# A change to a kernel

A Trainium2 kernel in raw Bass. Each change is traced through the code before it is run; then its result is given, and at the end why.

## The inputs

From the reference program:

~~~python
D_MODEL = 1024
BATCH = 1
SEQ = 1024
DEPTH = 1
DEC_BATCH = 8
DEC_SEQ = 1
PAST_LEN = 2048
PAGE_SIZE = 128
HEADS_A = 16
KV_HEADS_A = 4
GROUP_A = HEADS_A // KV_HEADS_A
HEAD_DIM_A = D_MODEL // HEADS_A
WINDOW = 128
HEADS_B = 4
DK_B = D_MODEL // 2 // HEADS_B
DV_B = D_MODEL // HEADS_B
GATE_RANK = 16
GATE_TEMP = 16.0
GLA_CHUNK = 64
PEER_HEADS = 8
N_KEYS = 128
N_EXPERTS = N_KEYS * N_KEYS
PEER_TOPK = 16
PEER_DKEY = 256
PEER_DHALF = PEER_DKEY // 2
PEER_BLOCK = 256
EPS = 1e-6
COLS = (HEADS_A * HEAD_DIM_A, KV_HEADS_A * HEAD_DIM_A, KV_HEADS_A * HEAD_DIM_A,
        HEADS_B * DK_B, HEADS_B * DK_B, HEADS_B * DV_B, HEADS_B * DV_B,
        GATE_RANK, D_MODEL, D_MODEL)
IN_COLS = sum(COLS)
kernel_name = "hybrid_swa_gla_peer_step"
_drawn_inputs = setup_inputs
def setup_inputs(seed: int = 0) -> dict:
    key = jax.random.key(seed)
    ks = jax.random.split(key, 20)
    f32 = jnp.float32
    nrm = lambda k, shape, scale: jax.random.normal(k, shape, f32) * scale
    return {
        "x_prompt": nrm(ks[0], (BATCH, SEQ, D_MODEL), 1.0),
        "x_sample": nrm(ks[1], (DEC_BATCH, DEC_SEQ, D_MODEL), 1.0),
        "cache_k_win": nrm(ks[2], (DEPTH, DEC_BATCH, WINDOW, KV_HEADS_A, HEAD_DIM_A), 1.0),
        "cache_v_win": nrm(ks[3], (DEPTH, DEC_BATCH, WINDOW, KV_HEADS_A, HEAD_DIM_A), 1.0),
        "state_gla": nrm(ks[4], (DEPTH, DEC_BATCH, HEADS_B, DK_B, DV_B), 1.0),
        "norm1_g": 1.0 + nrm(ks[5], (DEPTH, D_MODEL), 0.05),
        "w_in": nrm(ks[6], (DEPTH, D_MODEL, IN_COLS), D_MODEL ** -0.5),
        "w_gla_gate": nrm(ks[7], (DEPTH, GATE_RANK, HEADS_B * DK_B), GATE_RANK ** -0.5),
        "b_gla_gate": nrm(ks[8], (DEPTH, HEADS_B * DK_B), 0.1),
        "attn_sinks": nrm(ks[9], (DEPTH, HEADS_A), 0.5),
        "gla_norm_g": 1.0 + nrm(ks[10], (DEPTH, DV_B), 0.05),
        "w_out": nrm(ks[11], (DEPTH, D_MODEL, D_MODEL), D_MODEL ** -0.5),
        "norm2_g": 1.0 + nrm(ks[12], (DEPTH, D_MODEL), 0.05),
        "peer_wq": nrm(ks[13], (DEPTH, D_MODEL, PEER_HEADS * PEER_DKEY), D_MODEL ** -0.5),
        "peer_subkeys": nrm(ks[14], (DEPTH, PEER_HEADS, 2, N_KEYS, PEER_DHALF), PEER_DHALF ** -0.5),
        "peer_u": nrm(ks[15], (DEPTH, N_EXPERTS, D_MODEL), D_MODEL ** -0.5),
        "peer_v": nrm(ks[16], (DEPTH, N_EXPERTS, D_MODEL), 0.5),
        "final_norm_g": 1.0 + nrm(ks[17], (D_MODEL,), 0.05),
    }
def setup_inputs(seed=0):
    import zlib
    import numpy as np
    out = dict(_drawn_inputs(seed))
    spreads = {}
    factors = {}
    for name, (base, spread) in spreads.items():
        noise = np.random.default_rng([zlib.crc32(name.encode()), seed]).standard_normal(out[name].shape)
        drawn = base * np.exp(spread * noise) if base else spread * noise
        out[name] = __import__('jax').numpy.asarray(drawn.astype(out[name].dtype))
    for name, factor in factors.items():
        out[name] = (out[name] * factor).astype(out[name].dtype)
    return out
~~~

## The kernel

This version passes the check below. Parts that the changes do not touch are left out, as marked.

~~~python
import numpy as np
import concourse.bass as bass
from concourse import mybir
from contextlib import ExitStack
P = 128
D = 1024
KC = D // P
SEQ = 1024
NS = 8
TILES = SEQ // P
CH = (2, 2, 2, 2)
NCH = len(CH)
TM = max(CH)
SC = 2
ST = TM
FIRST = [sum(CH[:c]) for c in range(NCH)]
CM = TM * P
HA, KVH, HD, W = 16, 4, 64, 128
HB, DK, DV = 4, 128, 256
RANK = 16
GATE_TEMP = 16.0
EPS = 1e-6
PH, NK, TOPK = 8, 128, 16
PAIRS = PH * TOPK
NEAR = 4
CANDS = NEAR * TOPK + (TOPK - NEAR) * NEAR
HC = 2 * PH
UC = 256
LV = 7
# ... lines 30 to 32 left out
         + [("wo", i) for i in range(4)] + [("wq", i) for i in range(8)])
NU = len(UNITS)
# ... lines 35 to 50 stand in the diff
GAPS = 9
S0 = 4
TAIL = 6
SEGS = list(range(XS + 1)) + ["S"] + list(range(XS + 1, TILES))
SEG_ITEMS = [NS if s == "S" else PAIRS for s in SEGS]
SEG_QUAD = [sum(SEG_ITEMS[:i]) // 2 for i in range(len(SEGS))]
# ... lines 57 to 101 stand in the diff
    c = np.zeros((P, C_END), np.float32)
    i = np.arange(P)
# ... lines 104 to 119 stand in the diff
    def at(self, key):
        return self.keys[key]
    def did(self, key):
        self.n += 1
        assert self.keys[key] == self.n, (key, self.keys[key], self.n)
        return 1
# ... lines 126 to 129 left out
def gla_units(c):
    return [(h, t, n) for h in range(HB) for t, n, R in pair_jobs(c) if R == P]
# ... lines 132 to 134 left out
def mixer_order(c):
    NQ = 4 * CH[c]
    at, A, B = [("at", n) for n in range(NQ + 2)], [("factors", n) for n in range(len(gla_units(c)))], [("gla", n) for n in range(len(gla_units(c)))]
    if c == SC:
        at = [at[0]] + [x for n in range(1, NQ + 2) for x in (at[n], ("sat", n - 1))]
# ... lines 140 to 159 left out
def marks(c):
    if c == 0:
        return {k: 0 for k, _ in stages(c)}
    lo = 0 if c == 1 else SEG_STEP[SEG_OF[FIRST[c - 1]]] - MARGIN
    hi = SEG_STEP[SEG_OF[FIRST[c]]] - MARGIN
    total, done, out = sum(w for _, w in stages(c)), 0, {}
# ... lines 166 to 172 left out
def rows_by_pe():
    rate = [1.0] * QUADS
    for c in range(1, NCH):
        last = None
        for (key, _) in stages(c):
            if last:
# ... lines 179 to 184 stand in the diff
        rows.append(max(0, min(2, int(debt + 0.5))))
        debt -= rows[-1]
# ... lines 187 to 193 left out
    kind, u = UNITS[i]
# ... lines 195 to 201 left out
def psum_jobs():
    jobs = []
    for c in range(NCH):
        NQ = 4 * CH[c]
# ... lines 206 to 250 left out
        for kind in ("rb", "gb"):
# ... lines 252 to 265 left out
def build(nc, a, o):
    fp32, u32, bf16 = mybir.dt.float32, mybir.dt.uint32, mybir.dt.bfloat16
# ... lines 268 to 270 left out
    with ctx:
        def sb(name, shape, dt=fp32):
            return ctx.enter_context(nc.sbuf_tensor(name, shape, dt))
        def sem(name):
            return ctx.enter_context(nc.semaphore(name))
        cst = sb("cst", [P, C_END])
        oab = sb("oab", [P, (TM + 1) * D])
        vgb = sb("vgb", [P, (TM + 1) * D])
        nTb = sb("nTb", [P, KC * (CM + NS)])
        arena = sb("arena", [P, max(8 * CM + 2048, 4096 + 256)])
        kaT = sb("kaT", [P, 2, P + CM])
        va = sb("va", [P, 1 + TM, KVH * HD])
        qkb = sb("qkb", [P, 2 * HB * CM])
        bTb = sb("bTb", [P, max(HB * CM, 2048)])
        wring = sb("wring", [P, WR, KC, UC])
        Pbb = sb("Pbb", [P, 2 * 4 * 256])
# ... lines 287 to 304 stand in the diff
        nsinkP = sb("nsinkP", [P, 1])
        fmS = sb("fmS", [P, FMB, NS])
        qz = sb("qz", [P, HB, NS, NS])
        st1 = sb("st1", [P, 1 + TM])
        rs1 = sb("rs1", [P, 1 + TM])
        stO = sb("stO", [P, 1 + TM, HB])
# ... lines 311 to 318 left out
        epst = sb("epst", [P, 1])
        yS = sb("yS", [P, HB, NS])
# ... lines 321 to 330 stand in the diff
        diag = sb("diag", [P, DIAGS, P])
        dg = sb("dg", [P, 2, GROUP])
        ag = sb("ag", [P, 2, GROUP])
        wgt = sb("wgt", [P, 2, GROUP])
        ixS = sb("ixS", [P, NS], u32)
        gT = sb("gT", [P, NS])
        wzS = sb("wzS", [P, NS * NS])
# ... lines 338 to 345 stand in the diff
        oa = oab[:, :].rearrange("p (t d) -> p t d", t=TM + 1)
        vog = vgb[:, :].rearrange("p (t d) -> p t d", t=TM + 1)
# ... lines 348 to 353 stand in the diff
            a0 = ringb if together(c) else arena
            gates0 = 5 * D if together(c) else 0
            Y = a0[:, gates0:gates0 + HB * CM].rearrange("p (h t) -> p h t", h=HB)
# ... lines 357 to 363 stand in the diff
        ogS = Pbb[0:NS, 0:D]
# ... lines 365 to 371 stand in the diff
        Pb = Pbb[:, :].rearrange("p (n i s) -> p n i s", n=2, i=4)
        vS = bTb[:, 0:2048].rearrange("p (b c) -> p b c", b=NS)
# ... lines 374 to 377 left out
        by_head = lambda x: x.rearrange("p (h k) -> p h k", h=PH)
# ... lines 379 to 389 stand in the diff
        jobs = psum_jobs()
        full = Signal(sem("full"), [k for k, _ in jobs])
# ... lines 392 to 396 left out
        def room(pe, key):
            n = number[key] - BANKS
            if n >= 0:
                before = jobs[n][0]
                pe.wait_ge(evac[owner[before]].sem, evac[owner[before]].at(before))
            return B(key)
        def emptied(eng, key):
            eng.wait_ge(evac[owner[key]].sem, evac[owner[key]].at(key))
# ... lines 405 to 420 left out
        d_out = sem("d_out")
# ... lines 422 to 438 left out
        e_ready = Signal(sem("e_ready"), gk)
# ... lines 440 to 456 left out
        ex_ready = Signal(sem("ex_ready"), both)
# ... lines 458 to 465 stand in the diff
        d_h = [sem(f"d_h{i}") for i in range(2)]
        d_y = [sem(f"d_y{i}") for i in range(2)]
# ... lines 468 to 539 stand in the diff
            g.memset(stO[:, :, :], 1.0)
# ... lines 541 to 544 left out
            g.memset(epst[:, :], EPS)
# ... lines 546 to 552 stand in the diff
                if LOAD_AT[n] == q:
# ... lines 554 to 556 left out
                    if SEGS[i] == "S":
                        sp.wait_ge(d_ns, stored(SC))
                        sp.dma_start(n2t[:, n % 2, :], o["n2"][SEQ + k].partition_broadcast(P)).then_inc(d_n2[n % 2], 16)
                    else:
# ... lines 561 to 567 stand in the diff
                        sp.wait_ge(d_hs, stored(SC))
                        sp.dma_start(acc[0:NS, i % 2, :], o["h"][SEQ:SEQ + NS, :]).then_inc(d_h[i % 2], 16)
                    else:
                        sp.wait_ge(d_hs, stored(tile_at(s)[0]))
                        sp.dma_start(acc[:, i % 2, :], o["h"][s * P:(s + 1) * P, :]).then_inc(d_h[i % 2], 16)
                if STORE_AT[i] == q:
                    sp.wait_ge(y_out, i + 1)
                    if s == "S":
                        sp.dma_start(o["ys"], acc[0:NS, i % 2, :]).then_inc(d_y[i % 2], 16)
                    else:
                        sp.dma_start(o["yp"][s * P:(s + 1) * P, :], sums_of(i)).then_inc(d_y[i % 2], 16)
        def sp_program(sp):
# ... lines 580 to 584 left out
            def load_x(c):
                sp.dma_start(oa[:, 0:CH[c], :], a["xp"][FIRST[c] * P:(FIRST[c] + CH[c]) * P, :].rearrange("(t p) d -> p t d", p=P))\
                    .then_inc(d_x[c], 16)
                if c == SC:
                    sp.dma_start(oa[0:NS, ST, :], a["xs"]).then_inc(d_x[c], 16)
# ... lines 590 to 595 stand in the diff
                for i, (kind, u) in enumerate(UNITS):
# ... lines 597 to 599 left out
                    if n >= WR:
                        last = unit_end(c, i - WR) if i >= WR else unit_end(c - 1, NU + i - WR)
                        sp.wait_ge(full.sem, full.at(last))
                    sp.dma_start(wring[:, n % WR, :, :].rearrange("p k c -> p (k c)"), a["w"][i]).then_inc(d_w[n % WR], 16)
# ... lines 604 to 622 left out
                    if (kind, u) == ("rb", 1) and c == SC:
                        emptied(sp, ("st", c, NG - 1, gla_units(c)[-1][2] - 1))
                        sp.wait_ge(full.sem, full.at(("st", c, NG - 1, gla_units(c)[-1][2] - 1)))
                        for b in range(NS):
                            if b >= S0:
                                quads(MARKS[c][("sgla", b - S0 + 1)])
                                sp.wait_ge(full.sem, full.at(("ogS", b - S0, 1)))
                                sp.dma_start(o["ss"][b - S0].rearrange("h p d -> p h d"), s0[b % S0]).then_inc(d_st[b % S0], 16)
                                sp.wait_ge(d_st[b % S0], 16 * (b // S0))
                            sp.dma_start(s0[b % S0], a["s0"][b].rearrange("h p d -> p h d")).then_inc(d_s0[b % S0], 16)
                        for b in range(NS - S0, NS):
                            quads(MARKS[c][("sgla", b + 1)])
                            sp.wait_ge(s0n.sem, s0n.at(b))
                            sp.dma_start(o["ss"][b].rearrange("h p d -> p h d"), s0[b % S0]).then_inc(d_st[b % S0], 16)
# ... lines 637 to 643 stand in the diff
                        sp.dma_start(o["kp"], kwin).then_inc(d_out, 16)
                        sp.dma_start(o["vp"], va[:, CH[c], :]).then_inc(d_out, 16)
                        sp.dma_start(o["sp"].rearrange("h p d -> p h d"), state[:, :, :]).then_inc(d_out, 16)
                    if (kind, u) == ("wo", 0):
# ... lines 648 to 651 left out
                        if c == SC:
                            sp.dma_start(vog[0:NS, ST, :], a["xs"]).then_inc(d_r[c], 16)
                        sp.dma_start(g2b, a["g2"].partition_broadcast(P)).then_inc(d_g2, 16)
                    if (kind, u) == ("wq", 1) and c < NCH - 1:
                        quads(MARKS[c][("n2", 0)])
                        sp.wait_ge(h_ready.sem, h_ready.at(c))
                        rows = slice(FIRST[c] * P, (FIRST[c] + CH[c]) * P)
# ... lines 659 to 676 left out
            sp.wait_ge(d_out, 16 * N_OUT)
        def pe_quad(pe, q):
            mm = nc.tensor.matmul
            for x in [2 * at + j for at in SUMS[q] for j in range(2)]:
                i, k = ITEMS[x]
                if not by_pe(x):
                    continue
# ... lines 684 to 693 stand in the diff
                    lhs, out = diag[:, diag_number[x] % DIAGS, :], vsum[:, :]
# ... lines 695 to 698 left out
                if x == end:
                    pe.drain()
                    pe.sem_inc(v_done, 1)
        def pe_sample_attention(pe, i):
            mm, tr = nc.tensor.matmul, nc.tensor.transpose
            if i == 0:
                pe.wait_ge(knew, 1)
                ps = room(pe, ("sS",))
                for half in range(2):
                    lo = half * 64
# ... lines 709 to 730 left out
                last.then_inc(full.sem, full.did(("sO",)))
# ... lines 732 to 761 left out
        def pe_program(pe):
# ... lines 763 to 793 left out
            for c in CC:
                CT, NQ = CH[c] * P, 4 * CH[c]
# ... lines 796 to 820 left out
                def attention(n):
# ... lines 822 to 831 left out
                            last.then_inc(full.sem, full.did(("S", c, n, g)))
# ... lines 833 to 844 left out
                    if n >= 2:
# ... lines 846 to 856 left out
                        last.then_inc(full.sem, full.did(("O", c, m)))
# ... lines 858 to 865 stand in the diff
                            last = tr(ps[:, Q * P:(Q + 1) * P], kaT[:, Q, CT:CT + P], ident)
                        last.then_inc(full.sem, full.did(("kwin",)))
# ... lines 868 to 874 left out
                            .then_inc(full.sem, full.did(("gate", c, h)))
# ... lines 876 to 879 left out
                        last.then_inc(full.sem, full.did(("gateS",)))
                before = []
                def recurrence(n):
                    h, t0, nt = gla_units(c)[n]
# ... lines 884 to 914 left out
                            .then_inc(full.sem, full.did(("st", c, n, j)))
# ... lines 916 to 956 left out
                for q in range(HC + 1):
# ... lines 958 to 965 left out
                    if q >= 1:
# ... lines 967 to 971 left out
                        last.then_inc(full.sem, full.did(("s", c, m)))
                if c == SC:
                    for g in range(4):
# ... lines 975 to 977 left out
                        last.then_inc(full.sem, full.did(("sR", g)))
                for i in range(12):
                    beside("rt", i)
# ... lines 981 to 993 stand in the diff
                n, m, at = diag_number[x], group_of(i, k), k % SEG_GSIZE[i]
                act.wait_ge(wgt_ready, m + 1)
# ... lines 996 to 1007 stand in the diff
            quad = [0]
# ... lines 1009 to 1012 left out
            def copy(dst, key, src, scale=1.0):
# ... lines 1014 to 1020 stand in the diff
                key = (kind, c, t, g)
                ps = filled(act, key)
                lo = CH[c] * P if R == NS else t * P
                copy(nT[:, 4 * g:4 * g + 4, lo:lo + R], key, ps[:, 0:4 * R].rearrange("p (k r) -> p k r", k=4))
            def sigmoid(kind, c, u, p):
# ... lines 1026 to 1032 left out
                    .then_inc(sig_ready.sem, sig_ready.did(key))
                act.wait_ge(sig_ready.sem, sig_ready.at(key))
# ... lines 1035 to 1041 stand in the diff
                CT, NQ, units = CH[c] * P, 4 * CH[c], gla_units(c)
                NG = len(units)
                Y, Tt, E, _, E0, _ = recurrence_room(c)
# ... lines 1045 to 1152 left out
                        act.wait_ge(full.sem, full.at(("st", c, n - 1, units[n - 1][2] - 1)))
# ... lines 1154 to 1158 left out
                        act.wait_ge(full.sem, full.at(("st", c, n, j)))
# ... lines 1160 to 1180 left out
                if c == SC:
                    act.drain()
                    for b in range(NS):
# ... lines 1184 to 1188 left out
                        act.sem_inc(s0a.sem, s0a.did(b))
                    beside("sgla", NS)
                    act.wait_ge(og_ready, 1)
                beside("rb", 0)
                emptied(act, ("st", c, NG - 1, units[-1][2] - 1))
# ... lines 1194 to 1200 stand in the diff
                    for u in range(4):
                        beside(kind, u)
# ... lines 1203 to 1226 left out
            for t, R in tiles_of(NCH - 1)[1:]:
                quads(MARKS[NCH - 1][("rt", 11)] + 6)
                route_exp(NCH - 1, t, R)
            quads(QUADS)
# ... lines 1231 to 1240 stand in the diff
                    n2 = n2t[:, n % 2, :]
                    if SEGS[i] == "S" or k == 0:
                        dve.wait_ge(d_n2[n % 2], 16 * (n // 2 + 1))
# ... lines 1244 to 1265 stand in the diff
                if SEG_DONE[i] == q:
                    dve.wait_ge(v_done, i + 1)
# ... lines 1268 to 1271 left out
                    TT(y, vsum[0:R, :], y, ALU.add).then_inc(y_sum, 1)
                if SEG_DONE[i] + 3 == q:
# ... lines 1274 to 1277 left out
                    STT(y, y, f, gfb[0:R, :], ALU.mult, ALU.mult).then_inc(y_out, 1)
            for x in [2 * at + j for at in SUMS[q] for j in range(2)]:
                if by_pe(x):
                    continue
                i, k = ITEMS[x]
# ... lines 1283 to 1293 stand in the diff
            cut = lambda lo, n: small[0:R, lo:lo + n]
            some = lambda lo, n: cut(lo, n * PAIRS).rearrange("p (a h k) -> p a h k", a=n, h=PH)
# ... lines 1296 to 1306 stand in the diff
                   vv[:, :, 0, lo:hi].rearrange("p h (k o) -> p h k o", o=1).broadcast_to((R, PH, n, js)),
                   vv[:, :, 1:2, 0:js].broadcast_to((R, PH, n, js)), ALU.add)
# ... lines 1309 to 1340 left out
            for half in range(2):
# ... lines 1342 to 1347 left out
                dve.drain()
                gap()
# ... lines 1350 to 1356 stand in the diff
            v.tensor_copy(sv, cd[:, :, 0:TOPK]).then_inc(sv_ready.sem, sv_ready.did((c, t)))
            dve.drain()
# ... lines 1359 to 1365 stand in the diff
            dve.drain()
            v.tensor_tensor(sv, sv, gs[0:R, :].rearrange("p (h o) -> p h o", o=1).broadcast_to((R, PH, TOPK)), ALU.mult)
            dve.drain()
        def dve_sample_attention(dve, i):
            v = nc.vector
            TT, TS, STT = v.tensor_tensor, v.tensor_scalar, v.scalar_tensor_tensor
            done = lambda x, key: x.then_inc(evac["sat"].sem, evac["sat"].did(key))
# ... lines 1373 to 1384 left out
            if i == 4:
# ... lines 1386 to 1390 left out
                TS(Ps, Ps, smS[:, 5:6], None, ALU.mult).then_inc(smx.sem, smx.did("p"))
            if i == 5:
                ps = filled(dve, ("sPT",))
# ... lines 1394 to 1400 stand in the diff
                nc.vector.tensor_copy(oa[0:NS, ST, g * 512:(g + 1) * 512], ps[0:NS, :])\
                    .then_inc(evac["sat"].sem, evac["sat"].did(("sOt", g)))
        def dve_sample_gla(dve, beside, gate_a):
            v = nc.vector
            done = lambda x, key: x.then_inc(evac["dve"].sem, evac["dve"].did(key))
# ... lines 1406 to 1408 left out
            dve.sem_inc(outs.sem, outs.did("kSn"))
            for b in range(NS + 1):
# ... lines 1411 to 1413 left out
                if b < NS:
# ... lines 1415 to 1424 left out
                    dve.sem_inc(s0n.sem, s0n.did(b))
# ... lines 1426 to 1432 left out
            v.tensor_copy(vog[0:NS, ST, :], ogS).then_inc(og_ready, 1)
# ... lines 1434 to 1453 stand in the diff
            TT, TS, STT = v.tensor_tensor, v.tensor_scalar, v.scalar_tensor_tensor
            done = lambda x, key: x.then_inc(evac["dve"].sem, evac["dve"].did(key))
# ... lines 1456 to 1460 left out
            dve.wait_ge(init, 1)
# ... lines 1462 to 1467 stand in the diff
                CT, NQ, units = CH[c] * P, 4 * CH[c], gla_units(c)
                NG = len(units)
                Y, Tt, E, Qd, E0, M1 = recurrence_room(c)
# ... lines 1471 to 1480 left out
                for t, R in tiles_of(c):
                    lo = CT if R == NS else t * P
# ... lines 1483 to 1553 left out
                        done(v.tensor_copy(ixS[:, :], ps[:, 0:NS]), ("eT",))
# ... lines 1555 to 1557 left out
                        done(v.tensor_copy(gT[:, :], ps[:, 0:NS]), ("gT",))
# ... lines 1559 to 1768 left out
    at = HA * HD
# ... lines 1770 to 1778 left out
def kernel(**inputs):
# ... lines 1780 to 1785 left out
    units = []
    for kind, u in UNITS:
        w = w_out if kind == "wo" else wq if kind == "wq" else w_in[:, cols[kind]]
        units.append(w[:, u * UC:(u + 1) * UC].reshape(KC, P, UC).transpose(1, 0, 2).reshape(P, KC * UC))
# ... lines 1790 to 1803 stand in the diff
    dt = mybir.dt.float32
    a = {k: nc.dram_tensor(f"in_{k}", v.shape, dt, kind="ExternalInput").ap() for k, v in arrays.items()}
# ... lines 1806 to 1814 left out
~~~

## The check

Each version is built for the chip and then run in the instruction-level simulator with its race detector on. The run must end, and the outputs must be finite and agree with the reference within bounds. A version can fail by a data race, a semaphore race, a deadlock, NaN or inf, wrong values, a read of memory that it has not written, or a refusal by the build. The simulator fills memory that was never written with NaN and refuses most reads of bytes that still belong to an earlier tile.

## Change 1, to the kernel above

~~~diff
--- before.py
+++ after.py
@@ -35,16 +35,14 @@
 WR = 2
 FMB = 19
 N_OUT = 7
-C_ID, C_DIST, C_RESET, C_MASK = 0, 128, 384, 512
-C_IOTA = C_MASK + 8 * 128
+C_ID, C_DIST, C_RESET = 0, 128, 384
+C_IOTA = C_RESET + 1
 C_DIST_S = C_IOTA + 16
 C_SLOPE_S = C_DIST_S + 128
 C_END = C_SLOPE_S + 1
-RING = 12
-LAG = 12
-SHORT = 2
-PIECES = 12
-GROUP = 16
+PIECES = 8
+SHORT = 1
+GROUP = 2
 DIAGS = 4
 XS = FIRST[SC] + CH[SC] - 1
 MARGIN = 8
@@ -57,45 +55,30 @@
 QU = sum(SEG_ITEMS) // 2
 ITEMS = [(i, k) for i, n in enumerate(SEG_ITEMS) for k in range(n)]
 SEG_OF = {s: i for i, s in enumerate(SEGS)}
-WHOLE = SEG_OF[FIRST[NCH - 1]]
-QW = SEG_QUAD[WHOLE]
-XW = 2 * QW
-DRAIN = LAG // 2
-STEPS = QU + DRAIN + SHORT
+STAY = SEG_OF[FIRST[NCH - 1]]
+STEPS = QU + SHORT
 QUADS = STEPS + TAIL
-DOT_STEP = [a if a < QW else a + DRAIN for a in range(QU)]
-SUM_STEP = [a + DRAIN + SHORT if a >= QW else a + LAG if a + LAG < QW else QW + (a + LAG - QW) // 2 for a in range(QU)]
+DOT_STEP = list(range(QU))
+SUM_STEP = [a + SHORT for a in range(QU)]
 DOTS = {DOT_STEP[a]: a for a in range(QU)}
 SUMS = {q: [a for a in range(QU) if SUM_STEP[a] == q] for q in range(QUADS + 1)}
 SEG_STEP = [DOT_STEP[a] for a in SEG_QUAD]
 SEG_SUMS = [SUM_STEP[a] for a in SEG_QUAD]
 SEG_DONE = [SUM_STEP[a + n // 2 - 1] + 1 for a, n in zip(SEG_QUAD, SEG_ITEMS)]
-SEG_GSIZE = [2 if i >= WHOLE else GROUP for i in range(len(SEGS))]
+SEG_GSIZE = [GROUP] * len(SEGS)
 SEG_GROUP = [sum((n + g - 1) // g for n, g in zip(SEG_ITEMS[:i], SEG_GSIZE)) for i in range(len(SEGS))]
 GROUP_STEP = {SEG_GROUP[i] + k // SEG_GSIZE[i]: (DOT_STEP[x // 2], x) for x, (i, k) in enumerate(ITEMS)}
-LOADS = [(i, k) for i, s in enumerate(SEGS[:WHOLE]) for k in (range(NS) if s == "S" else range(1))]
+LOADS = [(i, k) for i, s in enumerate(SEGS[:STAY]) for k in (range(NS) if s == "S" else range(1))]
 LOAD_OF = {x: n for n, x in enumerate(LOADS)}
 LOAD_QUAD = [SEG_QUAD[i] + k // 2 for i, k in LOADS]
 LOAD_END = [SEG_QUAD[i] + (k if SEGS[i] == "S" else PAIRS - 1) // 2 for i, k in LOADS]
 LOAD_AT = [max(0, LOAD_QUAD[n] - (1 if SEGS[i] == "S" else 10), *([LOAD_END[n - 2]] if n >= 2 else [])) for n, (i, k) in enumerate(LOADS)]
 STORE_AT = [q + 4 for q in SEG_DONE]
-ACC_AT = [max(SEG_SUMS[i] - 6, *([STORE_AT[i - 2]] if i >= 2 else [0])) for i in range(WHOLE)]
+ACC_AT = [max(SEG_SUMS[i] - 6, *([STORE_AT[i - 2]] if i >= 2 else [0])) for i in range(STAY)]
 def load_of(i, k):
     return LOAD_OF[(i, k if SEGS[i] == "S" else 0)]
 def group_of(i, k):
     return SEG_GROUP[i] + k // SEG_GSIZE[i]
-def ring_places():
-    places, n = {}, 0
-    for q in range(QW + DRAIN):
-        rows = [("u", 2 * q + j) for j in range(2)] if q < QW else []
-        rows += [("v", 2 * at + j) for at in SUMS[q] if at < QW for j in range(2)]
-        for x in rows:
-            places[x] = (n % RING, n // RING)
-            n += 1
-    return places, n
-PLACE, ROWS = ring_places()
-OLD_USES = [(ROWS - r + RING - 1) // RING for r in range(RING)]
-FREED = [(ROWS + 2 * j) % RING for j in range(RING // 2)]
 def slopes():
     return [2.0 ** (-8.0 * (h + 1) / HA) for h in range(HA)]
 def constants():
@@ -104,16 +87,19 @@
     c[:, C_ID:C_ID + P] = np.eye(P)
     dist = i[:, None] + P - np.arange(2 * P)[None, :]
     c[:, C_DIST:C_DIST + 2 * P] = np.where((dist >= 0) & (dist < W), -dist, NEG)
-    c[:, C_RESET:C_RESET + P] = 1.0
-    for l in range(LV):
-        m = (P // 2) >> l
-        s, t = i[:, None], i[None, :]
-        c[:, C_MASK + l * P:C_MASK + (l + 1) * P] = (t // (2 * m) == s // (2 * m)) & (t % (2 * m) >= m) & (s % (2 * m) < m)
-    c[:, C_MASK + LV * P:C_MASK + (LV + 1) * P] = np.eye(P)
+    c[:, C_RESET] = 1.0
     c[:, C_IOTA:C_IOTA + 16] = np.arange(16)
     c[:, C_DIST_S:C_DIST_S + P] = -(P - 1 - i)[None, :]
     c[:, C_SLOPE_S] = np.array(slopes())[i % HA]
     return c
+def level_masks():
+    c, i = np.zeros((P, 8, P), np.float32), np.arange(P)
+    for l in range(LV):
+        m = (P // 2) >> l
+        s, t = i[:, None], i[None, :]
+        c[:, l] = (t // (2 * m) == s // (2 * m)) & (t % (2 * m) >= m) & (s % (2 * m) < m)
+    c[:, LV] = np.eye(P)
+    return c.reshape(P, 8 * P)
 class Signal:
     def __init__(self, sem, keys):
         self.sem, self.keys, self.n = sem, {k: i + 1 for i, k in enumerate(keys)}, 0
@@ -179,6 +165,9 @@
                 for q in range(MARKS[c][last], MARKS[c][key]):
                     rate[q] = BY_PE[last[0]]
             last = key
+    for i, s in enumerate(SEGS):
+        for a in range(SEG_QUAD[i] + SEG_ITEMS[i] // 2 - 2, SEG_QUAD[i] + SEG_ITEMS[i] // 2):
+            rate[SUM_STEP[a]] = 0.0
     rows, debt = [], 0.0
     for r in rate:
         debt += r
@@ -287,18 +276,15 @@
         glag = sb("glag", [P, DV])
         state = sb("state", [P, HB, DV])
         scT = sb("scT", [P, 2, P])
-        E0b = sb("E0b", [P, 256])
         kdTok = sb("kdTok", [P, 2, P])
-        val = sb("val", [P, 1 + TM, HC, TOPK])
-        idx = sb("idx", [P, 1 + TM, HC, TOPK], u32)
-        eidx = sb("eidx", [P, 2, TM, PAIRS], u32)
-        gate = sb("gate", [P, 2, TM, PAIRS])
-        gateS = sb("gateS", [NS, PAIRS])
-        eidS = sb("eidS", [NS, PAIRS])
+        val = sb("val", [P, TM, HC, TOPK])
+        idx = sb("idx", [P, TM, HC, TOPK], u32)
+        eidx = sb("eidx", [P, 3, PAIRS], u32)
+        gate = sb("gate", [P, 3, PAIRS])
+        maskb = sb("maskb", [P, 8, P], bf16)
         vkS = sb("vkS", [NS, 2, KVH * HD])
         g1c = sb("g1c", [P, KC])
         wz = sb("wz", [P, KC, RANK])
-        zbT = sb("zbT", [RANK, CM])
         wg = sb("wg", [RANK, HB * DK])
         bg = sb("bg", [P, HB])
         nsink = sb("nsink", [P, HA])
@@ -321,10 +307,8 @@
         tS = sb("tS", [P, HB, NS])
         aS = sb("aS", [P, HB, NS])
         qSs = sb("qSs", [P, HC, NS])
-        oS = sb("oS", [HD, P])
         gs = sb("gs", [P, PH])
-        junk = sb("junk", [P, D], bf16)
-        ringb = sb("ringb", [P, RING * D])
+        ringb = sb("ringb", [P, PIECES * 2 * D])
         n2t = sb("n2t", [P, 2, D])
         acc = sb("acc", [P, 2, D])
         gfb = sb("gfb", [P, D])
@@ -338,8 +322,8 @@
         fs = sb("fs", [P, 2, 2])
         ident = cst[:, C_ID:C_ID + P]
         dist = cst[:, C_DIST:C_DIST + 2 * P]
-        ones = cst[:, C_RESET:C_RESET + P]
-        masks = cst[:, C_MASK:C_MASK + 8 * P].rearrange("p (l t) -> p l t", l=8)
+        ones = cst[:, C_RESET:C_RESET + 1].broadcast_to((P, P))
+        masks = maskb[:, :, :]
         iota = cst[:, C_IOTA:C_IOTA + TOPK]
         distS = cst[:, C_DIST_S:C_DIST_S + P]
         slopeS = cst[:, C_SLOPE_S:C_SLOPE_S + 1]
@@ -348,6 +332,12 @@
         nT = nTb[:, :].rearrange("p (k t) -> p k t", k=KC)
         qbT, kbT = (qkb[:, i * HB * CM:(i + 1) * HB * CM].rearrange("p (h t) -> p h t", h=HB) for i in range(2))
         vaS, kSn = vkS[:, 0, :], vkS[:, 1, :]
+        gateS, eidS = vkS[:, 0, 0:PAIRS], vkS[:, 0, PAIRS:2 * PAIRS]
+        zbT = val[0:RANK, 0, :, :].rearrange("p q k -> p (q k)")
+        oS = qSs[0:HD, :, :].rearrange("p q b -> p (q b)")
+        E0b = bTb[:, HB * CM:HB * CM + 256]
+        valS = scT[0:NS, :, :].rearrange("p j t -> p (j t)").rearrange("p (q k) -> p q k", q=HC)
+        idxS = kdTok[0:NS, :, :].rearrange("p j t -> p (j t)").bitcast(u32).rearrange("p (q k) -> p q k", q=HC)
         qaT = arena[:, 0:8 * CM].rearrange("p (b t) -> p b t", b=8)
         PT = arena[:, 8 * CM:8 * CM + 2048].rearrange("p (n g c) -> p n g c", n=2, g=2)
         def recurrence_room(c):
@@ -357,7 +347,7 @@
             Tt = a0[:, gates0 + HB * CM:gates0 + 2 * HB * CM].rearrange("p (h t) -> p h t", h=HB)
             E = a0[:, 0:8 * 256].rearrange("p (l t) -> p l t", l=8)
             Qd = a0[:, 8 * 256:16 * 256].rearrange("p (l t) -> p l t", l=8)
-            E0 = [a0[:, 16 * 256:17 * 256], E0b[:, :]]
+            E0 = [a0[:, 16 * 256:17 * 256], E0b]
             M1 = (ringb[:, 8 * D:9 * D] if together(c) else Pbb[:, 0:D]).rearrange("p (l t) -> p l t", l=8)
             return Y, Tt, E, Qd, E0, M1
         s0 = [arena[:, i * D:(i + 1) * D].rearrange("p (h d) -> p h d", h=HB) for i in range(S0)]
@@ -365,7 +355,7 @@
         qh = arena[:, 0:2 * CM].rearrange("p (n t) -> p n t", n=2)
         tmp = arena[:, 2 * CM:3 * CM].rearrange("p (t n) -> p t n", n=NK)
         tmpS = arena[:, 2 * CM:2 * CM + 512].rearrange("p (t n) -> p t n", n=NK)
-        SsT, Ps, PsT = scT[:, 0, :], kdTok[:, 0, :], E0b[:, 0:P]
+        SsT, Ps, PsT = scT[:, 0, :], kdTok[:, 0, :], scT[:, 1, :]
         bT = bTb[:, 0:HB * CM].rearrange("p (h t) -> p h t", h=HB)
         kTs = bTb[:, 0:2048].rearrange("p (q b s) -> p q b s", q=2, b=NS)
         keysT = bTb[:, 0:2048].rearrange("p (q n) -> p q n", q=HC)
@@ -379,11 +369,7 @@
         cands = lambda buf, lo: [by_head(buf[:, lo + i * PH * CANDS:lo + (i + 1) * PH * CANDS]) for i in range(2)]
         cand_of = lambda c: cands(arena, 2304) if c == NCH - 1 else cands(vgb, 0)
         small = bTb[:, 0:1920]
-        ring = [ringb[:, r * D:(r + 1) * D] for r in range(RING)]
-        flat = wring[:, :, :, :].rearrange("p w k c -> p (w k c)")
-        piece = [flat[:, 0:2 * D], flat[:, 2 * D:4 * D], nTb[:, 0:2 * D], arena[:, 0:2 * D], qkb[:, 0:2 * D],
-                 n2t[:, :, :].rearrange("p i d -> p (i d)")] + [ringb[:, r * D:(r + 2) * D] for r in FREED]
-        assert len(piece) == PIECES
+        piece = [ringb[:, r * 2 * D:(r + 1) * 2 * D] for r in range(PIECES)]
         BANKS = 6
         bank = [ctx.enter_context(nc.psum_tensor(f"bank{i}", [P, 512], fp32)) for i in range(BANKS)]
         vsum = ctx.enter_context(nc.psum_tensor("vsum", [P, D], fp32))
@@ -458,8 +444,6 @@
         picked = Signal(sem("picked"), both)
         routed = Signal(sem("routed"), [*CC])
         outs = Signal(sem("outs"), ["kSn", "kwin", "state"])
-        gathered = [sem(f"gathered{r}") for r in range(RING)]
-        slot_used = [sem(f"slot_used{r}") for r in range(RING)]
         piece_here = [sem(f"piece_here{r}") for r in range(PIECES)]
         piece_used = [sem(f"piece_used{r}") for r in range(PIECES)]
         d_n2 = [sem(f"d_n2{i}") for i in range(2)]
@@ -468,72 +452,48 @@
         d_gf = sem("d_gf")
         gelu_done, wgt_ready, diag_ready = sem("gelu_done"), sem("wgt_ready"), sem("diag_ready")
         v_done, y_sum, y_rms, y_out = sem("v_done"), sem("y_sum"), sem("y_rms"), sem("y_out")
+        y_square, d_msk = sem("y_square"), sem("d_msk")
         eT_done, gT_done = sem("eT_done"), sem("gT_done")
         def unit_end(c, i):
             kind, u = UNITS[i]
             if kind in ("fm", "wq"):
                 return ("fm" if kind == "fm" else "q", c, 2 * u + 1)
             return (kind, c, u, pair_jobs(c)[-1][0])
+        def slot_of(c, t):
+            return (FIRST[c] + t) % 3
         def tile_at(tile):
             c = max(c for c in CC if FIRST[c] <= tile)
             return c, tile - FIRST[c]
         def used(x):
-            kind, i = x
-            if i < XW:
-                r, n = PLACE[x]
-                return slot_used[r], n + 1
-            n = i - XW
+            kind, n = x
             return piece_used[n % PIECES], 2 * (n // PIECES) + (1 if kind == "u" else 2)
         def row_used(eng, x):
             eng.wait_ge(*used(x))
         def row_here(eng, x):
-            kind, i = x
-            if i < XW:
-                r, n = PLACE[x]
-                eng.wait_ge(gathered[r], 16 * (n + 1))
-                return ring[r]
-            n = i - XW
+            kind, n = x
             eng.wait_ge(piece_here[n % PIECES], 16 * (n // PIECES + 1))
             return piece[n % PIECES][:, 0:D] if kind == "u" else piece[n % PIECES][:, D:2 * D]
         def sums_of(i):
             R = NS if SEGS[i] == "S" else P
-            return vog[:, tile_at(SEGS[i])[1], :] if i >= WHOLE else acc[0:R, i % 2, :]
+            return vog[:, tile_at(SEGS[i])[1], :] if i >= STAY else acc[0:R, i % 2, :]
         diagonals = [x for x, (i, k) in enumerate(ITEMS) if by_pe(x) and SEGS[i] != "S"]
         diag_number = {x: n for n, x in enumerate(diagonals)}
         def pool_quad(pool, q):
-            whole = q in DOTS and DOTS[q] >= QW
-            rows = [("u", 2 * DOTS[q] + j) for j in range(2)] if q in DOTS else []
-            rows += [("v", 2 * at + j) for at in SUMS[q] if at < QW for j in range(2)]
-            for kind, x in rows:
+            for x in (2 * q, 2 * q + 1):
                 i, k = ITEMS[x]
-                if kind == "u" and k == 0:
-                    if SEGS[i] == "S":
+                if SEGS[i] == "S":
+                    if k == 0:
                         pool.wait_ge(eT_done, 1)
-                    else:
-                        pool.wait_ge(picked.sem, picked.at(tile_at(SEGS[i])))
-                if SEGS[i] == "S":
                     at = ixS[:, k:k + 1]
                 else:
-                    c, t = tile_at(SEGS[i])
-                    at = eidx[:, c % 2, t, k:k + 1]
-                place = bass.IndirectOffsetOnAxis(ap=at, axis=0)
-                if whole:
-                    s, n = (x - XW) % PIECES, (x - XW) // PIECES
-                    if n:
-                        pool.wait_ge(piece_used[s], 2 * n)
-                    elif s == PIECES - RING // 2 - 1:
-                        row_used(pool, ("u", XW - 1))
-                    elif s >= PIECES - RING // 2:
-                        for r in range(2):
-                            r += FREED[s - (PIECES - RING // 2)]
-                            pool.wait_ge(slot_used[r], OLD_USES[r])
-                    pool.indirect_dma_start(out=piece[s], out_offset=None, in_=a["uv"], in_offset=place).then_inc(piece_here[s], 16)
-                    continue
-                r, n = PLACE[(kind, x)]
+                    if k == 0:
+                        pool.wait_ge(picked.sem, picked.at(tile_at(SEGS[i])))
+                    at = eidx[:, slot_of(*tile_at(SEGS[i])), k:k + 1]
+                r, n = x % PIECES, x // PIECES
                 if n:
-                    pool.wait_ge(slot_used[r], n)
-                pool.indirect_dma_start(out=ring[r], out_offset=None, in_=a["u"] if kind == "u" else a["v"], in_offset=place)\
-                    .then_inc(gathered[r], 16)
+                    pool.wait_ge(piece_used[r], 2 * n)
+                pool.indirect_dma_start(out=piece[r], out_offset=None, in_=a["uv"], in_offset=bass.IndirectOffsetOnAxis(ap=at, axis=0))\
+                    .then_inc(piece_here[r], 16)
         def pool_program(pool):
             g = nc.gpsimd
             g.memset(st1[:, :], 1.0)
@@ -546,7 +506,7 @@
             g.memset(wzS[:, :], 0.0)
             pool.drain()
             pool.sem_inc(init, 1)
-            for q in range(STEPS):
+            for q in range(QU):
                 pool_quad(pool, q)
         def sp_quad(sp, q):
             for n, (i, k) in enumerate(LOADS):
@@ -561,7 +521,7 @@
                         sp.wait_ge(d_ns, stored(tile_at(SEGS[i])[0]))
                         sp.dma_start(n2t[:, n % 2, :], o["n2"][SEGS[i] * P:(SEGS[i] + 1) * P, :]).then_inc(d_n2[n % 2], 16)
             for i, s in enumerate(SEGS):
-                if i < WHOLE and ACC_AT[i] == q:
+                if i < STAY and ACC_AT[i] == q:
                     if i >= 2:
                         sp.wait_ge(d_y[i % 2], 16 * (i // 2))
                     if s == "S":
@@ -590,6 +550,7 @@
             load_x(0)
             sp.dma_start(cst[:, :], a["cst"]).then_inc(d_cst, 16)
             sp.dma_start(g1c[:, :], a["g1c"]).then_inc(d_cst, 16)
+            sp.dma_start(ringb[:, 0:8 * P], a["msk"]).then_inc(d_msk, 16)
             sp.dma_start(wz[:, :, :], a["wz"]).then_inc(d_cst, 16)
             for c in CC:
                 NG = len(gla_units(c))
@@ -637,7 +598,7 @@
                         sp.wait_ge(outs.sem, outs.at("kSn"))
                         sp.dma_start(o["ks"][:, W - 1, :], kSn).then_inc(d_out, 16)
                     if (kind, u) == ("rb", 1):
-                        sp.wait_ge(e_ready.sem, e_ready.at((c, NG - 1)))
+                        emptied(sp, ("st", c, NG - 1, gla_units(c)[-1][2] - 1))
                         sp.dma_start(keysT, a["keysT"]).then_inc(d_keys, 16)
                     if (kind, u) == ("rb", 1) and c == NCH - 1:
                         sp.wait_ge(outs.sem, outs.at("state"))
@@ -684,10 +645,9 @@
                 sample = SEGS[i] == "S"
                 first, end = PE_ENDS[i]
                 if x == first and i:
-                    pe.wait_ge(y_sum, i)
+                    pe.wait_ge(y_square, i)
                 if sample:
-                    if k == 0:
-                        pe.wait_ge(wgt_ready, group_of(i, 0) + 1)
+                    pe.wait_ge(wgt_ready, group_of(i, k) + 1)
                     lhs, out = wzS[:, k * NS:(k + 1) * NS], vsum[0:NS, :]
                 else:
                     pe.wait_ge(diag_ready, diag_number[x] + 1)
@@ -858,8 +818,8 @@
                 def between():
                     if c == SC + 1:
                         pe.wait_ge(routed.sem, routed.at(SC))
-                        tr(room(pe, ("eT",))[:, 0:NS], eidS[:, :], ident[0:NS, 0:NS]).then_inc(full.sem, full.did(("eT",)))
-                        tr(room(pe, ("gT",))[:, 0:NS], gateS[:, :], ident[0:NS, 0:NS]).then_inc(full.sem, full.did(("gT",)))
+                        tr(room(pe, ("eT",))[:, 0:NS], eidS, ident[0:NS, 0:NS]).then_inc(full.sem, full.did(("eT",)))
+                        tr(room(pe, ("gT",))[:, 0:NS], gateS, ident[0:NS, 0:NS]).then_inc(full.sem, full.did(("gT",)))
                     if c == NCH - 1:
                         ps = room(pe, ("kwin",))
                         for Q in range(2):
@@ -981,13 +941,7 @@
             quads(QUADS)
         def act_quad(act, q):
             A = nc.scalar.activation
-            for m, (at, x) in GROUP_STEP.items():
-                if at + 1 == q:
-                    i, k = ITEMS[x]
-                    width = k % SEG_GSIZE[i] + 1
-                    row_used(act, ("u", x))
-                    A(ag[:, m % 2, 0:width], dg[:, m % 2, 0:width], ACT.Gelu).then_inc(gelu_done, 1)
-            for x in [2 * at + j for at in SUMS[q + 1] for j in range(2)]:
+            for x in [2 * at + j for at in SUMS[q] for j in range(2)]:
                 if x not in diag_number:
                     continue
                 i, k = ITEMS[x]
@@ -996,12 +950,19 @@
                 if n >= DIAGS:
                     row_used(act, ("v", diagonals[n - DIAGS]))
                 A(diag[:, n % DIAGS, :], ident, ACT.Copy, scale=wgt[:, m % 2, at:at + 1]).then_inc(diag_ready, 1)
+            for m, (at, x) in GROUP_STEP.items():
+                if at == q:
+                    i, k = ITEMS[x]
+                    width = k % SEG_GSIZE[i] + 1
+                    row_used(act, ("u", x))
+                    A(ag[:, m % 2, 0:width], dg[:, m % 2, 0:width], ACT.Gelu).then_inc(gelu_done, 1)
             for i, s in enumerate(SEGS):
                 if SEG_DONE[i] + 1 == q:
                     R = NS if s == "S" else P
                     act.wait_ge(y_sum, i + 1)
-                    A(junk[0:R, :], sums_of(i), ACT.Square, accum_out=fs[0:R, i % 2, 0:1])
+                    A(vsum[0:R, :], sums_of(i), ACT.Square, accum_out=fs[0:R, i % 2, 0:1])
                     act.drain()
+                    act.sem_inc(y_square, 1)
                     A(fs[0:R, i % 2, 1:2], fs[0:R, i % 2, 0:1], ACT.Sqrt, scale=1.0 / D, bias=epst[0:R, 0:1]).then_inc(y_rms, 1)
         def act_program(act):
             A = nc.scalar.activation
@@ -1014,7 +975,7 @@
                 A(dst, src, ACT.Copy, scale=scale).then_inc(evac["act"].sem, evac["act"].did(key))
             def norm_stats(c, i, src):
                 for t, R in tiles_of(c):
-                    A(junk[0:R, :], src[0:R, t, :], ACT.Square, accum_out=st1[0:R, t:t + 1])
+                    A(nTb[0:R, 0:D], src[0:R, t, :], ACT.Square, accum_out=st1[0:R, t:t + 1])
                     act.drain()
                 A(rs1[:, :], st1[:, :], ACT.Sqrt, scale=1.0 / D, bias=epst[:, 0:1]).then_inc(ss1.sem, ss1.did((c, i)))
             def evac_turn(kind, c, g, t, R):
@@ -1035,7 +996,7 @@
                 act.sem_inc(evac["act"].sem, evac["act"].did(key))
             def route_exp(c, t, R):
                 act.wait_ge(sv_ready.sem, sv_ready.at((c, t)))
-                x = gateS[:, :] if R == NS else gate[:, c % 2, t, :]
+                x = gateS if R == NS else gate[:, slot_of(c, t), :]
                 A(x, x, ACT.Exp).then_inc(ex_ready.sem, ex_ready.did((c, t)))
             act.wait_ge(init, 1)
             for c in CC:
@@ -1194,7 +1155,7 @@
                 act.drain()
                 for t, R in tiles_of(c):
                     for h in range(HB):
-                        A(junk[0:R, h * DV:(h + 1) * DV], vog[0:R, t, h * DV:(h + 1) * DV], ACT.Square, accum_out=stO[0:R, t, h:h + 1])
+                        A(Pbb[0:R, h * DV:(h + 1) * DV], vog[0:R, t, h * DV:(h + 1) * DV], ACT.Square, accum_out=stO[0:R, t, h:h + 1])
                     act.drain()
                 A(rsO[:, :, :], stO[:, :, :], ACT.Sqrt, scale=1.0 / DV, bias=epst[:, 0:1]).then_inc(ssO.sem, ssO.did(c))
                 for kind in ("rb", "gb"):
@@ -1231,10 +1192,10 @@
         def dve_quad(dve, q):
             v = nc.vector
             TT, STT = v.tensor_tensor, v.scalar_tensor_tensor
-            for x in [2 * DOTS[q] + j for j in range(2)] if q in DOTS else []:
+            def dot(x):
                 i, k = ITEMS[x]
                 m, at = group_of(i, k), k % SEG_GSIZE[i]
-                if i >= WHOLE:
+                if i >= STAY:
                     n2 = oa[:, tile_at(SEGS[i])[1], :]
                 else:
                     n = load_of(i, k)
@@ -1244,22 +1205,25 @@
                 row = row_here(dve, ("u", x))
                 v.tensor_tensor_reduce(out=row, in0=row, in1=n2, scale=1.0, scalar=0.0, op0=ALU.mult, op1=ALU.add,
                                        accum_out=dg[:, m % 2, at:at + 1]).then_inc(used(("u", x))[0], 1)
+            if q in DOTS:
+                dot(2 * DOTS[q])
             for m, (at, x) in GROUP_STEP.items():
                 i, k = ITEMS[x]
-                if at + (1 if i >= WHOLE else 2) == q:
+                if at + 1 == q:
                     dve.wait_ge(gelu_done, m + 1)
+                    size = SEG_GSIZE[i]
+                    lo = k - size + 1
                     if SEGS[i] == "S":
-                        TT(wzS[:, 0::NS + 1], ag[:, m % 2, 0:NS], gT[:, :], ALU.mult).then_inc(wgt_ready, 1)
+                        TT(wzS[:, (NS + 1) * lo:(NS + 1) * k + 1:NS + 1], ag[:, m % 2, 0:size], gT[:, lo:lo + size], ALU.mult).then_inc(wgt_ready, 1)
                     else:
-                        (c, t), size = tile_at(SEGS[i]), SEG_GSIZE[i]
-                        lo = k - size + 1
                         old = [n for n, y in enumerate(diagonals) if group_of(*ITEMS[y]) <= m - 2]
                         if old:
                             dve.wait_ge(diag_ready, old[-1] + 1)
                         old = [y for ys in DVE_ROWS for y in ys if group_of(*ITEMS[y]) <= m - 2]
                         if old:
                             row_used(dve, ("v", old[-1]))
-                        TT(wgt[:, m % 2, 0:size], ag[:, m % 2, 0:size], gate[:, c % 2, t, lo:lo + size], ALU.mult).then_inc(wgt_ready, 1)
+                        TT(wgt[:, m % 2, 0:size], ag[:, m % 2, 0:size], gate[:, slot_of(*tile_at(SEGS[i])), lo:lo + size], ALU.mult)\
+                            .then_inc(wgt_ready, 1)
             for i, s in enumerate(SEGS):
                 R = NS if s == "S" else P
                 y = sums_of(i)
@@ -1283,11 +1247,13 @@
                 m, before, at = group_of(i, k), DVE_ROWS[i].index(x), k % SEG_GSIZE[i]
                 if before:
                     row_used(dve, ("v", DVE_ROWS[i][before - 1]))
-                elif i < WHOLE:
+                elif i < STAY:
                     dve.wait_ge(d_h[i % 2], 16 * (i // 2 + 1))
                 dve.wait_ge(wgt_ready, m + 1)
                 row, y = row_here(dve, ("v", x)), sums_of(i)
                 STT(y, row, wgt[:, m % 2, at:at + 1], y, ALU.mult, ALU.add).then_inc(used(("v", x))[0], 1)
+            if q in DOTS:
+                dot(2 * DOTS[q] + 1)
         def route_tile(dve, c, t, R, gap):
             v = nc.vector
             TT = v.tensor_tensor
@@ -1296,11 +1262,13 @@
             xf = cut(0, HC * TOPK).rearrange("p (q k) -> p q k", q=HC)
             piu, pif, pij, e01 = some(256, 4).bitcast(u32), some(768, 4), some(1280, 2), some(1536, 2)
             posu = by_head(cut(1792, PAIRS).bitcast(u32))
-            vv = val[0:R, t, :, :].rearrange("p (h c) k -> p h c k", c=2)
-            sv = by_head(gateS[0:R, :] if R == NS else gate[:, c % 2, t, :])
+            if R == NS:
+                dve.wait_ge(d_out, 64)
+            vv = (valS if R == NS else val[:, t, :, :]).rearrange("p (h c) k -> p h c k", c=2)
+            sv = by_head(gateS if R == NS else gate[:, slot_of(c, t), :])
             cd, cd2 = (x[0:R, :, :] for x in cand_of(c))
             oh = onehot[0:R]
-            v.tensor_copy(xf, idx[0:R, t, :, :])
+            v.tensor_copy(xf, idxS if R == NS else idx[:, t, :, :])
             for lo, hi, js, at in ((0, NEAR, TOPK, 0), (NEAR, TOPK, NEAR, NEAR * TOPK)):
                 n = hi - lo
                 TT(cd[:, :, at:at + n * js].rearrange("p h (i j) -> p h i j", i=n),
@@ -1350,7 +1318,7 @@
                 v.tensor_reduce(e01[:, half], oh, axis=AX.X, op=ALU.add)
             dve.drain()
             e = lambda i: e01[:, i].rearrange("p h k -> p (h k)")
-            dst = eidS[0:R, :] if R == NS else eidx[:, c % 2, t, :]
+            dst = eidS if R == NS else eidx[:, slot_of(c, t), :]
             v.scalar_tensor_tensor(dst, e(0), float(NK), e(1), ALU.mult, ALU.add).then_inc(picked.sem, picked.did((c, t)))
             TT(cd[:, :, 0:TOPK], sv, sv[:, :, 0:1].broadcast_to((R, PH, TOPK)), ALU.subtract)
             dve.drain()
@@ -1359,7 +1327,7 @@
         def gates(dve, c, t, R):
             v = nc.vector
             dve.wait_ge(ex_ready.sem, ex_ready.at((c, t)))
-            sv = by_head(gateS[0:R, :] if R == NS else gate[:, c % 2, t, :])
+            sv = by_head(gateS if R == NS else gate[:, slot_of(c, t), :])
             v.tensor_reduce(gs[0:R, :], sv, axis=AX.X, op=ALU.add)
             dve.drain()
             v.reciprocal(gs[0:R, :], gs[0:R, :])
@@ -1394,7 +1362,7 @@
                 done(v.tensor_copy(PsT, ps[:, 0:P]), ("sPT",))
             if i == 7:
                 ps = filled(dve, ("sO",))
-                done(v.tensor_copy(oS[:, :], ps[0:HD, 0:P]), ("sO",))
+                done(v.tensor_copy(oS, ps[0:HD, 0:P]), ("sO",))
         def dve_sample_attended(dve):
             for g in range(2):
                 ps = filled(dve, ("sOt", g))
@@ -1434,20 +1402,21 @@
         def best(dve, ps, n, R, t0, q, key, room_):
             v = nc.vector
             src = lambda t: ps[0:R, t * P:(t + 1) * P]
-            at = lambda buf, t, lo: (buf[0:R, t0, q + t, lo:lo + 8] if t0 == ST else buf[0:R, t, q, lo:lo + 8])
+            val_, idx_ = (valS, idxS) if t0 == ST else (val, idx)
+            at = lambda buf, t, lo: (buf[:, q + t, lo:lo + 8] if t0 == ST else buf[0:R, t, q, lo:lo + 8])
             for t in range(n):
-                v.max(at(val, t, 0), src(t))
+                v.max(at(val_, t, 0), src(t))
             dve.drain()
             for t in range(n):
-                v.max_index(at(idx, t, 0), at(val, t, 0), src(t))
-                last = v.match_replace(room_[0:R, t, :], at(val, t, 0), src(t), -3.0e38)
+                v.max_index(at(idx_, t, 0), at(val_, t, 0), src(t))
+                last = v.match_replace(room_[0:R, t, :], at(val_, t, 0), src(t), -3.0e38)
             last.then_inc(evac["dve"].sem, evac["dve"].did(key))
             dve.drain()
             for t in range(n):
-                v.max(at(val, t, 8), room_[0:R, t, :])
+                v.max(at(val_, t, 8), room_[0:R, t, :])
             dve.drain()
             for t in range(n):
-                v.max_index(at(idx, t, 8), at(val, t, 8), room_[0:R, t, :])
+                v.max_index(at(idx_, t, 8), at(val_, t, 8), room_[0:R, t, :])
             dve.drain()
         def dve_program(dve):
             v = nc.vector
@@ -1462,6 +1431,8 @@
             dve.wait_ge(d_cst, 48)
             dve.wait_ge(d_par, 80)
             dve.wait_ge(d_gf, 16)
+            dve.wait_ge(d_msk, 16)
+            v.tensor_copy(maskb[:, :, :], ringb[:, 0:8 * P].rearrange("p (l t) -> p l t", l=8))
             TS(nsink[:, :], nsink[:, :], -1.0, None, ALU.mult)
             TS(nsinkP[:, :], nsinkP[:, :], -1.0, None, ALU.mult)
             for c in CC:
@@ -1790,14 +1761,14 @@
     kc = x["cache_k_win"][0].reshape(NS, W, KVH * HD)
     vc = x["cache_v_win"][0].reshape(NS, W, KVH * HD)
     arrays = {
-        "xp": f(x["x_prompt"][0]), "xs": f(x["x_sample"][:, 0]), "cst": constants(), "w": f(np.stack(units)),
+        "xp": f(x["x_prompt"][0]), "xs": f(x["x_sample"][:, 0]), "cst": constants(), "msk": level_masks(), "w": f(np.stack(units)),
         "g1c": f(x["norm1_g"][0].reshape(KC, P).T), "wz": f(w_in[:, cols["z"]].reshape(KC, P, RANK).transpose(1, 0, 2)),
         "wg": f(x["w_gla_gate"][0]), "bg": f(x["b_gla_gate"][0].reshape(HB, DK).T), "sinks": f(x["attn_sinks"][0]),
         "sinksP": f(np.tile(x["attn_sinks"][0], NS)[:, None]), "g2": f(x["norm2_g"][0]), "glag": f(x["gla_norm_g"][0]),
         "gf": f(x["final_norm_g"]), "kc": f(kc), "vc": f(vc), "vcs": f(np.roll(vc, -1, axis=1).transpose(1, 0, 2)),
         "kTs": f(kc[:, 1:].reshape(NS, W - 1, 2, P).transpose(3, 2, 0, 1)),
         "keysT": f(x["peer_subkeys"][0].reshape(HC, NK, P).transpose(2, 0, 1)),
-        "s0": f(x["state_gla"][0]), "u": f(x["peer_u"][0]), "v": f(x["peer_v"][0]),
+        "s0": f(x["state_gla"][0]),
         "uv": f(np.concatenate([x["peer_u"][0], x["peer_v"][0]], axis=1)),
     }
     nc = bacc.Bacc("TRN2", target_bir_lowering=False, num_devices=1)
~~~

### Trace

1. Hunks in order.
- Constants: `C_MASK` goes, `C_RESET` is one column, `PIECES = 8`, `SHORT = 1`, `GROUP = 2`.
- Schedule: `SUM_STEP[a] = a + 1` throughout; `STAY` replaces `WHOLE`; the row ring goes.
- `level_masks()` is a new input `msk`, loaded into `ringb`, copied to bf16 `maskb`.
- `rows_by_pe`: rate 0 for the last two quads of a segment.
- Buffers: `E0b`, `zbT`, `oS`, `gateS`, `eidS`, `valS`, `idxS` and `PsT` become views; `junk` goes; `eidx` and `gate` have three slots; `ringb` is 16 rows.
- `pool_quad`: one gather of `uv` per item.
- SP: `keysT` waits for the last `st` evacuation.
- PE: waits `y_square`, and `wgt_ready` per sample group.
- ACT: diagonals at their own quad, Gelu at `at == q`, squares into `vsum`, `nTb`, `Pbb`.
- DVE: `dot(2q)`, weights, sums, `dot(2q+1)`; a `d_out` wait of 64; `best` picks `valS`.

2. Mask load. `cst`, `g1c` and `wz` still give 48 on `d_cst`; `msk` has its own `d_msk`. DVE waits 16, then copies `ringb[:, 0:1024]` to 8 by 128 bf16, holding only 0 and 1, exact. Can a gather overwrite `ringb` first? Item 0 waits `picked`, which DVE raises in `route_tile`, long after the copy. Closed.

3. Gather ring. Items 0 to 7 take pieces 0 to 7 with no wait. Item 8 has r=0, n=1 and waits `piece_used[0] >= 2`: one increment by the dot (value 1) and one by the sum (2). Item 1023: r=7, n=127, waits 254. `used` gives 2n+1 for u and 2n+2 for v. Can v arrive before u? The sum needs `wgt_ready`, which needs Gelu, which needs the dots. No. Both halves lie in one 2048-column piece, matching `uv`.

4. Quad order for a tile. Quad q: DVE runs dot(2q), waits `gelu_done` for group q-1, writes the weights, sums those of items 2q-2 and 2q-1 that PE does not, runs dot(2q+1). ACT at quad q waits `wgt_ready` for group q-1, builds diagonals, then waits the second dot and runs Gelu for group q. DVE needs only Gelu q-1 from ACT quad q-1, so no cycle. `dg[:, q%2]` is rewritten after DVE waited Gelu q-2 in quad q-1. `ag[:, q%2]` is rewritten after the second dot of quad q, which follows the weights q-2 on DVE. The dict `GROUP_STEP` keeps the last item, so width is 2 and `lo = k-1`.

5. Segment end, the suspicion of a deadlock. Let L be the last sum step. PE at L+1 waits `y_square`, raised by ACT at quad L+2 after its diagonals. How many diagonals can be outstanding? At most two at L+1 and two at L+2, four in all, equal to `DIAGS = 4`; the fourth waits for one of the previous segment, already used. DVE at L+2 reads items of quad L+2, whose pieces were freed by quad L-2, summed at L-1. `v_done` comes from rows in the old segment. No cycle. With sample rows PE needs no diagonal, and the same piece count holds.

6. `vsum` as scratch. DVE's add raises `y_sum`; ACT waits it, writes 1024 fp32 to two banks, drains and raises `y_square`; PE starts segment i only at `y_square >= i`. ScalarE may write 4-byte data to PSUM, up to 4K elements. DVE's read of these banks is complete and PE's writes wait, so no two engines meet there.

7. Sample weights. For lo=2, k=3 the slice is 18:28:9, giving 18 and 27, the diagonal positions of blocks 2 and 3. PE waits `group_of(i, k) + 1`. For lo=6: 54 and 63, inside 64. Right.

8. Three slots. Tile 3 takes slot 0, held by tile 0. Chunk 1's stages run to `SEG_STEP` of tile 2 less 8, quad 120; tile 0 is summed by 64 and routing is last. Tile 5 takes slot 2 after tile 2; tile 7 takes slot 1, of tile 4, far behind. DVE waited every `piece_here`, so the index reads are over too.

9. Aliases. `zbT` is 16 by 256 in `val[.., 0]`: read by the gate matmuls before `best` writes `val`, and next written after the routing. `oS` is 16*8 = 128 columns of `qSs`, which the later query projection fills. `gateS` and `eidS` overwrite `vaS`; the store of `vaS` must be over. Seven outputs less `kp`, `vp`, `sp` leave four, 64, and those three are issued only in the last chunk after `state`. `valS` and `idxS` are 256 columns each, after the recurrence is finished with `scT` and `kdTok`.

10. `E0b` in `bTb[1024:1280]` overlaps `keysT`. The old wait on `e_ready` is replaced by `emptied(sp, ("st", c, NG - 1, ...))`. Could SP stall here while DVE needs its loads? The same wait already stands at this unit for `c == SC`, and the last chunk waits `state` there. The preceding SP quad lines are left out. The sample buffers `kTs` and `vS` share this area with `bT`, whose gate writes precede the recurrence; the exact lines are left out.

11. Scratch writes. `nTb` is overwritten by `norm_stats`. At a chunk's start ACT has passed `route_exp`, which follows all scores and so all query matmuls. For the second norm the `wo` results it squares need the matmuls finished. `Pbb` is overwritten after `emptied` for the last `st` and, in SC, after `og_ready`, when `ogS` has been copied.

12. Space. New visible columns: large buffers through `Pbb` 24914; through `maskb` 29010; through `wg` and the sinks 30191; small state and `qSs` about 30842; `ringb` 16384, `n2t`, `acc`, `gfb` bring 52354 with `gs`; `diag` and the rest 52962. That is 211848 bytes against about 208 KiB, about 1,000 left. Growth is 1197 columns, 4788 bytes. The unseen lines 311 to 318 hold further small buffers and perhaps `g2b`, so the total cannot be formed. This stays the chief doubt.

13. Tail. The last sum is at step QU, `SEG_DONE` QU+1, store at QU+5, and `QUADS` is QU+7, so everything runs. The pool loop over `range(QU)` issues all items.

14. Weighing: no printed line gives a fault. The riskiest new access is ACT's square into `vsum`, closed by `pe.wait_ge(y_square, i)`. Residual risk lies in the SBUF total and in the aliases whose readers are left out. The forecast is a pass.

Verdict before the run: it passes the check (chance of passing: 71 in 100).

### Result

The version deadlocked.

~~~text
DeadlockException: Deadlock detected!
simulate(): machine quiescent with 10 timeline(s) still parked — deadlock:
  Core 0: PE waits for ACT, ACT waits for PE.
  Core 0: PE is stuck at I-7820 (EventSemaphore, just before kernel.py:657): y_square (Sem193) is 1 and must be >= 2. ACT I-13653 (Drain, just before kernel.py:966) would add 1, but comes 4 instructions after I-13647, where ACT is stuck; 7 more instructions would add to it.
  Core 0: ACT is stuck at I-13647 (Activation, kernel.py:1020): full (Sem100) is 345 and must be >= 346. PE I-7831 (Matmult, kernel.py:776) would add 1, but comes 10 instructions after I-7820, where PE is stuck; 384 more instructions would add to it.
  Core 0: PL is stuck at I-1605 (RegisterMove, just before kernel.py:495): piece_used0 (Sem171) is 65 and must be >= 66. PE I-7822 (Matmult, kernel.py:657) would add 1, but comes 2 instructions after I-7820, where PE is stuck; 192 more instructions would add to it.
  Core 0: SP is stuck at I-269 (DMACopy, kernel.py:564): full (Sem100) is 345 and must be >= 346. PE I-7831 (Matmult, kernel.py:776) would add 1, but comes 10 instructions after I-7820, where PE is stuck; 384 more instructions would add to it.
  Core 0: DVE is stuck at I-19787 (EventSemaphore, just before kernel.py:1225): gelu_done (Sem186) is 130 and must be >= 131. ACT I-13650 (
~~~

## Trying a fix

The message says that PE holds at `y_square` 1 of 2 and ACT at `full` 345 of 346, which a later PE matmul would raise. Segment 1 ends with dot quad 127, so its last sum is at 128 and `SEG_DONE[1]` is 129. Pool's missing increment on `piece_used0` belongs to item 256, summed at 129, so PE is in quad 129. ACT squares segment 1 only at `SEG_DONE[i] + 1`, quad 130. `gelu_done` at 130 shows its quad 129 over; the stalled Activation is likely chunk work between the quads. DVE's line is cut. The changed PE wait, from `y_sum` to `y_square`, set this off: it points one quad forward. Step 5 weighed quads alone. ACT must square in quad `SEG_DONE[i]`, where `y_sum` is raised; delaying PE's rows would disturb the schedule.

~~~diff
--- before.py
+++ after.py
@@ -958,5 +958,5 @@
                     A(ag[:, m % 2, 0:width], dg[:, m % 2, 0:width], ACT.Gelu).then_inc(gelu_done, 1)
             for i, s in enumerate(SEGS):
-                if SEG_DONE[i] + 1 == q:
+                if SEG_DONE[i] == q:
                     R = NS if s == "S" else P
                     act.wait_ge(y_sum, i + 1)
~~~

In quad 129 ACT needs `y_sum` from DVE's quad 129, which needs only `v_done` from PE's quad 128 or earlier. Diagonals there wait on rows that PE has already summed, and the Gelu on dots whose pieces were freed by quad 126. So PE's wait no longer reaches past chunk work. No space or count changes. A later fault in the aliases or stores may still be hidden behind this one, as the run stopped early. Chance of passing: 66 in 100.

The patched version passed the check.

The run confirms that squaring in quad `SEG_DONE[i]` cures the deadlock and that it hid no further fault that the check finds; the patched version was not run on a chip. It gives up a quad of slack: ACT now meets `y_sum` in DVE's own quad. Two words overstate. "ACT must square" there: starting PE's new rows a quad later would also meet the wait. "needs only `v_done`": DVE's quad 129 first waits for the gathered row of its first dot and for `gelu_done` from ACT's quad 128. The stalled Activation (`kernel.py:1020`) and the matmul that it waits for (`kernel.py:776`) stand in lines left out; that both are chunk work is read from their line numbers, while the cycle itself is in the message.

## Why change 1 failed

Each engine runs its program in order, so a wait in quad q has to be met by work no later than another engine's quad q, unless no stage work ahead of the signal needs what the waiting engine issues after its wait. Before the change `pe.wait_ge(y_sum, i)` kept the rule, because DVE raises `y_sum` in quad `SEG_DONE[i]` itself. A chip would hang too, because the semaphore cycle is in the program.

The trace in hindsight. Step 5 had the decisive fact: "PE at L+1 waits `y_square`, raised by ACT at quad L+2 after its diagonals." It then checked only quad work, the diagonals against `DIAGS = 4`, the freed pieces and `v_done`, and closed with "No cycle", which is false.

The printed `marks(c)` shows that more lies between two quads. For chunk 2, `lo` is 128 - 8 = 120 and `hi` is 256 - 8 = 248, so its stages surround this boundary, and ACT's stage code calls `filled(act, key)` on PE output.

Step 14 named that very wait as the line that closes the risk; it guards the overwrite of `vsum` but forms the cycle. Its "no printed line gives a fault" is false too: the wait in `pe_quad` and the later signal in `act_quad` are both printed. Step 12's chief doubt, space, was unfounded: the kernel built, and the patched version passed with the same buffers.

To carry over. When a wait in an interleaved schedule moves to a different producer, compare the quad where the consumer waits with the quad where the producer signals. If the signal is later, check every stage dependency between the two quads, beyond the buffers of the quad work itself.
